# A change to a kernel

A Trainium2 kernel in raw Bass. Each change is traced through the code before it is run; then its result is given, and at the end why.

## The inputs

From the reference program:

~~~python
D_MODEL = 1024
BATCH = 1
SEQ = 512
DEPTH = 1
M_HEADS = 4
M_V_DIM = 128
M_QK_DIM = 64
M_CHUNK = 64
A_HEADS = 8
A_HEAD_DIM = 64
WINDOWS = (128, 512, 2048)
DILATIONS = (1, 4, 16)
ROT_DIM = A_HEAD_DIM // 4
ROPE_THETA = 500000.0
MIX_WIDTH = M_HEADS * M_V_DIM + A_HEADS * A_HEAD_DIM
IN_SPLITS = (M_HEADS * M_QK_DIM, M_HEADS * M_QK_DIM, M_HEADS * M_V_DIM, M_HEADS * M_V_DIM,
             4 * M_HEADS, A_HEADS * A_HEAD_DIM, A_HEADS * A_HEAD_DIM, A_HEADS * A_HEAD_DIM)
IN_COLS = sum(IN_SPLITS)
D_FF = 2816
N_MOD = 9
HALF_STEP = 0.5
EPS = 1e-6
NEG_INF = -1e30
DEPTH_2 = 2
RMS_EPS = 1e-6
LN_EPS = 1e-5
MIX_WIDTH_2 = D_MODEL
POOL_WIDTH = MIX_WIDTH_2 // 2
POOL_WINDOWS = (2, 4, 8, 16)
POOL_GROUPS = len(POOL_WINDOWS)
POOL_GROUP_DIM = POOL_WIDTH // POOL_GROUPS
SSM_WIDTH = MIX_WIDTH_2 - POOL_WIDTH
SSM_GROUP_DIM = 16
SSM_GROUPS = SSM_WIDTH // SSM_GROUP_DIM
SSM_STATE = 64
DT_MIN = 0.001
DT_MAX = 0.1
CONV_CHANNELS = D_MODEL
CONV_KERNEL = 31
def setup_inputs(seed=0):
    out = dict(first_inputs(seed))
    for name, value in second_inputs(seed + 1).items():
        if name != "x":
            out[name + "_2"] = value
    return out
def setup_inputs(seed=0):
    import zlib
    import numpy as np
    out = dict(_drawn_inputs(seed))
    spreads = {}
    factors = {'g_ffn1': 8.0,
     'g_mix': 7.428,
     'g_q': 8.0,
     'g_k': 8.0,
     'g_mh': 64.0,
     'g_ffn2': 8.0,
     'pool_scale_2': 3.244,
     'ssm_log_dt_2': 19.77,
     'ssm_a_re_2': 64.0,
     'ssm_a_im_2': 19.319,
     'ssm_b_re_2': 30.32,
     'ssm_b_im_2': 29.632,
     'ssm_c_re_2': 30.032,
     'ssm_c_im_2': 30.176,
     'conv_b_2': 4.371,
     'conv_ln_g_2': 2.742,
     'conv_ln_b_2': 8.0}
    for name, (base, spread) in spreads.items():
        noise = np.random.default_rng([zlib.crc32(name.encode()), seed]).standard_normal(out[name].shape)
        drawn = base * np.exp(spread * noise) if base else spread * noise
        out[name] = __import__('jax').numpy.asarray(drawn.astype(out[name].dtype))
    for name, factor in factors.items():
        out[name] = (out[name] * factor).astype(out[name].dtype)
    return out
~~~

## The kernel

This version passes the check below. Parts that the changes do not touch are left out, as marked.

~~~python
from contextlib import ExitStack
import numpy as np
import concourse.bass as bass
from concourse import mybir
F32 = mybir.dt.float32
F32R = mybir.dt.float32r
ALU = mybir.AluOpType
ACT = mybir.ActivationFunctionType
P = 128
S = 512
D = 1024
KT = D // P
# ... lines 13 to 15 left out
RING = 4
# ... lines 17 to 29 left out
N_FIN, N_EVEN, N_ODD, N_LAST = 3, 4, 5, 6
# ... lines 31 to 60 left out
    return 6 if kt in TURN_IN_6 else 7
# ... lines 62 to 90 left out
    half = DH // 8
# ... lines 92 to 112 left out
def upto(eng, sem, value):
    if isinstance(value, int) and value <= 0:
        return
    eng.wait_ge(sem, value)
# ... lines 117 to 127 left out
def build_program(nc, a, out):
    ctx = ExitStack()
    with ctx:
        place = [(nc.sbuf_base + 31) // 32 * 32]
        at_of = {}
        def sb(name, shape, dt=F32):
# ... lines 134 to 136 left out
            at_of[name] = off
            return nc.alloc_sbuf_tensor_at(name, shape, dt, offset=off)
# ... lines 139 to 145 left out
        w_hi = sb("w_hi", [P, RING, KT, P], F32R)
        w_lo = sb("w_lo", [P, RING, KT, P], F32R)
        w_in = sb("w_stage", [P, RING, KT, P])
# ... lines 149 to 153 left out
        gs = sb("gs", [P, 3 * KT])
# ... lines 155 to 157 left out
        rs = sb("rs", [P, S])
        sq = sb("sq", [P, 2, S])
        tmp = sb("tmp", [P, 2, S])
        tmp2 = sb("tmp2", [P, 2, S])
        mx = sb("mx", [P, 4, 4 * AH])
# ... lines 163 to 169 stand in the diff
            def put(name, shape, dt=F32):
                off = at_of[name] = at[0]
                at[0] += (4 * int(np.prod(shape[1:])) + 31) // 32 * 32
                assert at[0] <= start + size, (name, at[0] - start - size)
                return nc.alloc_sbuf_tensor_at(name, shape, dt, offset=off)
            return put
        H_AT = at_of["h_hi"]
# ... lines 177 to 187 left out
        put = region(at_of["a_hi"] + KT * S * 4, 3 * S * 4)
# ... lines 189 to 191 left out
        put = region(at_of["a_lo"] + KT * S * 4, 3 * S * 4)
# ... lines 193 to 288 left out
        ps = [ctx.enter_context(nc.psum_tensor(f"ps{i}", [P, S], F32)) for i in range(8)]
        w_loaded = [sem(f"w_loaded{i}") for i in range(RING)]
        w_hi_ready = sem("w_hi_ready")
        w_split = sem("w_split")
        w_used = sem("w_used")
# ... lines 294 to 299 left out
        sq_ready, sq_used, ln_ready, rs_ready = sem("sq_ready"), sem("sq_used"), sem("ln_ready"), sem("rs_ready")
# ... lines 301 to 303 left out
        shift_sum, lead_ready = sem("shift_sum"), sem("lead_ready")
# ... lines 305 to 329 left out
        even_read, ut_done, ut_ready, uc_done, uc_ready = (sem("even_read"), sem("ut_done"), sem("ut_ready"),
# ... lines 331 to 348 left out
        w_gu = [a["w_gu1"][0], a["w_gu2"][0]]
        w_dn = [a["w_down1"][0], a["w_down2"][0]]
        def ada_sum_of(q):
            return ada_acc1[:] if isinstance(q, int) and q == 1 else ada_acc[:]
        def sums_of(q):
            return ps[3] if isinstance(q, int) and q == 0 else ps[7]
        def cols_of(w, at, n=P):
            return w.rearrange("(k p) n -> p k n", p=P)[:, :, bass.ds(at, n)]
# ... lines 357 to 361 left out
        def _(sp):
            sp.wait_ge(zeroed, 1)
            sp.dma_start(rows[C_C:C_C + KT, :], a["c"].rearrange("a (r q) -> (a r) q", q=P)).then_inc(c_in, 16)
            sp.dma_start(ident[:], a["ident"]).then_inc(c_in, 16)
            sp.dma_start(x_rows[:], a["x"][0].rearrange("(t p) d -> p t d", p=P)).then_inc(x_in, 16)
            for name, at, n in ROWS[1:]:
                src = a[name]
                src = src.rearrange("a b -> (a b)") if len(src.shape) == 2 else src
                sp.dma_start(rows[at:at + n, :], src.rearrange("(r q) -> r q", q=P)).then_inc(const_in, 16)
            for name, at in (("g_q", G_Q), ("g_k", G_K)):
                for k in range(2):
                    sp.dma_start(rows[at:at + 1, 64 * k:64 * k + 64], a[name]).then_inc(const_in, 16)
            sp.dma_start(rows[GATE_B:GATE_B + 1, 0:16],
                         a["gate_bias"].rearrange("o g h -> o (g h)")).then_inc(const_in, 16)
            sp.dma_start(rows2[0:72], a["b_ada"][0].rearrange("(r q) -> r q", q=P)).then_inc(const_in, 16)
            def load(i, c, src):
                upto(sp, w_split, i * RING + (c - RING + 1))
                sp.dma_start(w_in[:, c % RING], src).then_inc(w_loaded[c % RING], 16)
            def ffn(n):
                for half in range(2):
                    t0, f0 = T_FFN[n] + half * 3 * HALF, half * HALF
                    for j in range(t0 == 0, 2):
                        load(0, t0 + j, cols_of(w_gu[n], f0 * P + j * FF))
                    if t0 == 0:
                        load(0, t0 + 2, cols_of(w_gu[n], (f0 + 1) * P))
# ... lines 387 to 394 stand in the diff
                        for j in range(4):
                            load(i, t0 + 2 * HALF + j, rows_of(w_dn[n], i * 4 + (f0 + j)))
                    rounds(sp, 0, 2, down)
                    for j in range(8, HALF):
                        load(0, t0 + 2 * HALF + j, rows_of(w_dn[n], f0 + j))
            ffn(0)
            for n, (what, _, at) in enumerate(IN_TILES):
                if what == "gates":
                    sp.wait_ge(w_split, T_MIX - RING + 1)
                    sp.dma_start(w_in[:, T_MIX % RING, :, 0:16], cols_of(a["w_in"][0], at, 16)) \
                        .then_inc(w_loaded[T_MIX % RING], 16)
                else:
                    if n == RING:
                        sp.wait_ge(shift_sum, 2)
                    load(0, T_MIX + n, cols_of(a["w_in"][0], at))
            for n in range(KT):
                load(0, T_OUT + n, cols_of(a["w_out"][0], n * P))
            ffn(1)
            for n in range(EVEN_IN):
                load(0, T_EVEN + n, cols_of(a["even_w_in_2"][0], EVEN_TILES[n] * P))
            for q in range(4):
                sp.wait_ge(w_split, T_GLU + q - RING + 1)
                sp.dma_start(w_in[:, (T_GLU + q) % RING].rearrange("p (k m) q -> p k (m q)", m=2),
                             a["ssm_w_glu_2"][0].rearrange("(k p) n -> p k n", p=P)
                             [:, :, GLU_TILES[q] * 2 * P:(GLU_TILES[q] + 1) * 2 * P]).then_inc(w_loaded[(T_GLU + q) % RING], 16)
            for n in range(KT):
                load(0, T_EOUT + n, cols_of(a["even_w_out_2"][0], n * P))
            for n in range(3 * KT):
                load(0, T_ODD + n, cols_of(a["odd_w_in_2"][0], [D, 0, 2 * D][n % 3] + n // 3 * P))
            for n in range(KT):
                load(0, T_OOUT + n, rows_of(a["odd_w_out_2"][0], n))
            for tt in range(ST):
                for half in (1, 0):
                    sp.wait_ge(out_copied[half], tt + 1)
                    at = slice(half * S, (half + 1) * S)
                    sp.dma_start(out[tt * P:(tt + 1) * P, at], y_rows[:, tt, at]).then_inc(out_stored, 16)
            sp.wait_ge(out_stored, 16 * 2 * ST)
        @block.gpsimd
        def _(pool):
# ... lines 434 to 436 left out
            def ada_load(q, j, kt):
                upto(pool, ada_done, q * KT + (kt - KT + 1))
                pool.dma_start(ada_w[:, kt], a["w_ada"][0][kt * P:(kt + 1) * P, bass.ds(j * D, D)]) \
                    .then_inc(ada_in[kt], 16)
# ... lines 441 to 448 stand in the diff
            pool.wait_ge(prod_ready, 2 * HALF)
            pool.wait_ge(ada_done, 9 * KT)
            pool.memset(vm[:, :, :, P:P + 1], 1.0).then_inc(zeroed, 1)
            for tile, name in ((swap, "swap"), (head_ones, "head_ones")):
                pool.dma_start(tile[:], a[name]).then_inc(mix_const, 16)
            pool.wait_ge(w_used, T_MIX)
# ... lines 455 to 460 left out
            for d in range(4):
                upto(pool, e_ready, 8 * (d - 1))
                for r in range(2):
                    row = d % 2 * 32 + d // 2 * 2 + r
                    pool.dma_start(bm[:, d % 2 * 2 + r], nm_d[row:row + 1, :].to_broadcast([P, S])).then_inc(bm_in[d % 2], 16)
            pool.wait_ge(qk_done, 8)
            pool.dma_start(ln_count[:], a["ln_count"]).then_inc(mix_const, 16)
            def set_up():
# ... lines 469 to 471 left out
                for r in range(2):
# ... lines 473 to 475 left out
                    pool.dma_start(s_ldt[64:80, r:r + 1], by_half(a["ssm_log_dt_2"][0].unsqueeze(1))[r]).then_inc(s5_in, 16)
# ... lines 477 to 541 left out
                def inputs_of(t):
# ... lines 543 to 545 left out
                    pool.nop().then_inc(xm_ready, 1)
# ... lines 547 to 594 left out
            def even_mixer():
# ... lines 596 to 602 left out
                def windows(g):
                    pool.wait_ge(even_read, 6 + 2 * g)
# ... lines 605 to 621 left out
                for kt in range(1, KT - 1):
                    pool.wait_ge(sq_ready, squares(N_EVEN, kt))
                    upto(pool, even_added, kt - 1)
                    pool.tensor_tensor(tmp[:, 0], tmp[:, 0], (sq if kt % 2 else tmp2)[:, 1], ALU.add).then_inc(even_added, 1)
                pool.wait_ge(w_used, T_EVEN)
# ... lines 627 to 638 left out
            def odd_mixer():
                pool.wait_ge(mix_ready, 2 * KT)
                pool.dma_start(cw_rows[:], a["conv_w_2"][0]).then_inc(cw_in, 16)
                pool.dma_start(g_rows[:], a["final_norm_2"].unsqueeze(0).to_broadcast([P, D])).then_inc(pool_in, 16)
# ... lines 643 to 648 left out
                        pool.wait_ge(tap_prod, m + 1)
                        pool.tensor_tensor(pacc[:, t % 2], pacc[:, t % 2], tap_of[m % 4], ALU.add).then_inc(pool_tap, 1)
            set_up()
            even_mixer()
# ... lines 653 to 659 stand in the diff
                act.wait_ge(w_loaded[c % RING], i * 16 + (c // RING + 1) * 16)
                upto(act, w_used, i * RING + (c - RING + 1))
                act.activation(w_hi[:, c % RING], w_in[:, c % RING], ACT.Copy).then_inc(w_hi_ready, 1)
            def square(n, kt):
                if n == 0:
                    upto(act, sq_used, kt - 1)
# ... lines 666 to 671 left out
                act.activation(rs[:] if kt == 0 else sq[:, kt % 2], xT[:, kt], ACT.Square).then_inc(sq_ready, 1)
            def two_squares(kt):
                if kt == 0:
                    act.preload_act_table_set("natural_log_exp_and_others")
                if kt >= 3:
                    act.wait_ge(sq_added, added(N_FIN, kt - 2))
                    act.wait_ge(even_added, kt - 2)
                ring = sq if kt % 2 else tmp2
                act.activation(rs[:] if kt == 0 else ring[:, 0], xT[:, kt], ACT.Square).then_inc(sq_ready, 1)
                act.activation(tmp[:, 0] if kt == 0 else ring[:, 1], xT[:, kt], ACT.Square,
# ... lines 682 to 684 left out
            def norm_rs(n):
                if n == 0:
                    act.preload_act_table_set("natural_log_exp_and_others")
                    act.wait_ge(sq_used, KT)
                else:
                    act.wait_ge(sq_used, SUMMED[n])
                act.activation(rs[:], ps[{0: 0, N_ODD: 3}.get(n, 1)][:], ACT.Ln, bias=eps[:], scale=1.0 / D).then_inc(ln_ready, 1)
                act.wait_ge(ln_ready, n + 1)
                act.activation(rs[:], rs[:], ACT.Exp, scale=-0.5).then_inc(rs_ready, 1)
            def final_and_even_rs():
                act.wait_ge(sq_used, SUMMED[N_FIN])
                act.activation(tmp2[:, 0], ps[0][:], ACT.Ln, bias=eps[:], scale=1.0 / D).then_inc(ln_ready, 1)
                act.wait_ge(ln_ready, N_FIN + 1)
                act.activation(tmp2[:, 1], tmp2[:, 0], ACT.Exp, scale=-1.0).then_inc(fin_chain, 1)
                act.wait_ge(fin_chain, 1)
                act.activation(tmp2[:, 0], tmp2[:, 0], ACT.Exp, scale=-0.5).then_inc(rs_ready, 1)
                act.wait_ge(fin_chain, 2)
                act.activation(tmp2[:, 1], tmp2[:, 1], ACT.Ln, bias=eps[:], scale=1.0 / D).then_inc(ln_ready, 1)
                act.wait_ge(ln_ready, N_EVEN + 1)
                act.activation(tmp2[:, 1], tmp2[:, 1], ACT.Exp, scale=-0.5).then_inc(rs_ready, 1)
            def modulate(m, shift):
                for kt in range(KT):
# ... lines 707 to 709 left out
                    elif m:
                        act.wait_ge(w_used, [None, T_MIX, T_FFN[1]][m] + 1)
                    act.activation(h_hi[:, kt], hn[kt % 4], ACT.Identity, bias=shift[:, kt:kt + 1]) \
                        .then_inc(h_hi_ready, 1)
            def ffn(n, norm_after, aside=None):
                for half in range(2):
                    t0, F0 = T_FFN[n] + half * 3 * HALF, (2 * n + half) * HALF
                    def hidden(i, f):
# ... lines 718 to 720 left out
                        if led:
                            act.wait_ge(lead_ready, [1, 3][n])
                            act.activation(tmp[:, 0], tmp[:, 0], ACT.Silu, bias=rcol[:, 0:1]).then_inc(silu_ready, 1)
                        else:
                            act.wait_ge(w_used, i * 4 + (t0 + 2 * f + 1))
                            act.activation(tmp[:, f % 2], ps[2 * (f % 2)][:], ACT.Silu).then_inc(silu_ready, 1)
                        act.wait_ge(prod_ready, i * 2 + (F0 + f + 1))
                        act.activation(a_hi[:, bass.ds(i * (2 * S) + f * S, S)], tmp2[:, f % 2], ACT.Copy) \
# ... lines 729 to 739 left out
                    if half == 1:
# ... lines 741 to 743 left out
                        for kt in range(KT):
                            act.wait_ge(x_new, X_FFN[n] + KT + kt + 1)
                            if norm_after == N_FIN:
# ... lines 747 to 750 left out
                            else:
                                square(norm_after, kt)
                                scaled_hi(kt, gs[:, KT:2 * KT])
                    hi(0, t1 + 12)
            for kt in range(KT + 1):
                if kt < KT:
                    act.wait_ge(x_t, kt + 1)
                    act.activation(xT[:, kt], ps[kt][:], ACT.Copy).then_inc(x_ready, 1)
                if kt:
                    act.wait_ge(x_ready, kt)
                    square(0, kt - 1)
            norm_rs(0)
            for c in range(1, 3):
                hi(0, c)
            act.wait_ge(mod_ready, 2)
            act.wait_ge(gs_ready, 1)
            modulate(0, sublayer(0)[1])
            ffn(0, 1)
            def take(n, qk, v):
                what, t, _ = IN_TILES[n]
# ... lines 771 to 773 left out
                act.wait_ge(w_used, T_MIX + n + 1)
# ... lines 775 to 778 left out
                elif what in ("aq", "ak"):
                    g_at = G_Q if qk < 4 else G_K
                    upto(act, qk_done, qk - 1)
                    act.activation(tmp[:, qk % 2], bank[:], ACT.Copy, scale=cols[:, g_at:g_at + 1])
                    act.activation(tmp2[:, qk % 2], bank[:], ACT.Square).then_inc(proj_read, 1)
# ... lines 784 to 835 left out
            def head_square(h):
                act.wait_ge(num_ready, COMPLETE[h])
                upto(act, hsum, h)
                act.activation(rs[:], hm[:, h].rearrange("p t q -> p (t q)"), ACT.Square).then_inc(hsq_ready, 1)
# ... lines 840 to 869 left out
            def copy_pt(q):
                if q == 0:
                    act.wait_ge(w_used, T_OUT)
# ... lines 873 to 908 left out
            def even_mixer():
                for n in range(EVEN_IN):
# ... lines 911 to 919 left out
                    elif n < 12 and n % 2 == 0:
                        act.wait_ge(even_read, n + 1)
                        act.activation(zp[(n - 4) // 2], zp[(n - 4) // 2], ACT.Silu).then_inc(z_ready, 1)
                    elif n >= 12:
                        act.wait_ge(even_read, n + 1)
# ... lines 925 to 943 left out
                for q in range(4):
                    hi(0, T_GLU + q + 2)
                    act.wait_ge(w_used, T_GLU + q // 2 * 2 + 2)
                    upto(act, glu_read, q - 1)
                    act.activation(tmp[:, q % 2], ps[[6, 7, 2, 3][q]][:], ACT.Tanh, scale=0.5).then_inc(glu_t, 1)
                    act.wait_ge(gp_ready, q + 1)
                    act.activation(a_hi[:, (4 + q) * S:(5 + q) * S], tmp2[:, q % 2], ACT.Copy).then_inc(mix_hi, 1)
# ... lines 951 to 957 left out
            def odd_mixer():
# ... lines 959 to 961 left out
                for kt in range(KT):
# ... lines 963 to 965 left out
                    else:
                        act.wait_ge(w_used, T_ODD + 2)
                    act.activation(h_hi[:, kt], cv[:, 4 + kt % 4], ACT.Copy).then_inc(h_hi_ready, 1)
                act.wait_ge(odd_read, 1)
                act.activation(tmp[:, 0], tmp[:, 0], ACT.Tanh, scale=0.5).then_inc(odd_read, 1)
                for n in range(1, 3 * KT):
# ... lines 972 to 976 left out
                    if n < 3 * KT - 1:
                        act.wait_ge(w_used, T_ODD + n + 1)
                    t = n // 3
                    if n % 3 == 0:
                        upto(act, g_ready, t - 1)
                        act.activation(tmp[:, t % 2], ps[n % 4][:], ACT.Tanh, scale=0.5).then_inc(odd_read, 1)
# ... lines 983 to 1012 left out
                act.activation(rs[:], lsq[:, 0], ACT.Ln, bias=ln_eps[:]).then_inc(lr_ready, 1)
                act.wait_ge(lr_ready, 3)
                act.activation(rs[:], rs[:], ACT.Exp, scale=-0.5).then_inc(lr_ready, 1)
                for t in range(KT + 1):
# ... lines 1017 to 1026 left out
                    if t == 1:
                        act.wait_ge(w_used, T_ODD + 3 * KT)
# ... lines 1029 to 1071 left out
        def _(dve):
# ... lines 1073 to 1078 left out
            def lo(i, c):
                dve.wait_ge(w_hi_ready, i * RING + (c + 1))
                dve.tensor_tensor(w_lo[:, c % RING], w_in[:, c % RING], w_hi[:, c % RING].bitcast(F32),
                                  ALU.subtract).then_inc(w_split, 1)
            def ada_add(q, kt):
                acc = ada_sum_of(q)
                dve.wait_ge(ada_in[kt], q * 16 + 16)
                if kt == 0:
                    if not (isinstance(q, int) and q < 2):
# ... lines 1088 to 1097 left out
            def scale_cols(sub, g):
                at = (3 * sub + 1) * KT
                dve.scalar_tensor_tensor(gs[:, sub * KT:(sub + 1) * KT], mod[:, at:at + KT], 1.0,
                                         cols[:, g:g + KT], ALU.add, ALU.mult).then_inc(gs_ready, 1)
            def modulate(n, m, scale, shift):
                if m:
                    lo(0, [None, T_MIX, T_FFN[1]][m] + 2)
# ... lines 1105 to 1112 stand in the diff
                                                 ALU.mult, ALU.mult).then_inc(hn_ready, 1)
                    if kt >= 2:
                        j = kt - 2
                        dve.wait_ge(h_hi_ready, H_NORM[m] * KT + j + 1)
                        dve.scalar_tensor_tensor(h_lo[:, j], hn[j % 4], shift[:, j:j + 1],
                                                 h_hi[:, j].bitcast(F32), ALU.add, ALU.subtract).then_inc(h_ready, 1)
            def add_square(n, kt):
                if 1 <= kt < KT - 1:
                    dve.wait_ge(sq_ready, squares(n, kt))
                    acc, src = rs[:], (sq if kt % 2 else tmp2)[:, 0] if n == N_FIN else sq[:, kt % 2]
                    if kt > 1:
                        dve.wait_ge(sq_added, added(n, kt - 1))
                    else:
                        dve.wait_ge(sq_ready, squares(n, 0))
                    dve.tensor_tensor(acc, acc, src, ALU.add).then_inc(sq_added, 1)
            def scaled_lo(m, kt, g):
                dve.wait_ge(h_hi_ready, m * KT + kt + 1)
                dve.scalar_tensor_tensor(h_lo[:, kt], xT[:, kt], g[:, kt:kt + 1], h_hi[:, kt].bitcast(F32),
                                         ALU.mult, ALU.subtract).then_inc(h_ready, 1)
            def ffn(n, sub, ada, aside=None):
                for half in range(2):
                    t0, F0 = T_FFN[n] + half * 3 * HALF, (2 * n + half) * HALF
                    def hidden(i, f, q=None):
                        for j in range(half == 0 and f == 0, 2):
                            lo(i, t0 + 2 * f + 2 + j)
# ... lines 1138 to 1141 left out
                        dve.wait_ge(w_used, i * 4 + (t0 + 2 * f + 2))
                        dve.tensor_tensor(tmp2[:, f % 2], tmp[:, f % 2], ps[2 * (f % 2) + 1][:], ALU.mult) \
# ... lines 1144 to 1146 left out
                        dve.tensor_tensor(a_lo[:, at], tmp2[:, f % 2], a_hi[:, at].bitcast(F32), ALU.subtract) \
# ... lines 1148 to 1171 left out
                    rounds(dve, 0, 2, lambda i: [lo(i, t1 + 2 + j) for j in range(4)])
                    lo(0, t1 + 10)
                    lo(0, t1 + 11)
                    for kt in range(KT):
                        if kt < KT - 1:
                            dve.wait_ge(down_done, (2 * n + half) * (KT - 1) + kt + 1)
                        else:
                            dve.wait_ge(w_used, t1 + HALF)
                        if half:
                            dve.wait_ge(x_new, X_FFN[n] + kt + 1)
                        dve.scalar_tensor_tensor(xT[:, kt], ps[kt][:], gate[:, sub * KT + kt:sub * KT + kt + 1],
                                                 xT[:, kt], ALU.mult, ALU.add).then_inc(x_new, 1)
                        if half and n == 0:
                            add_square(1, kt - 1)
# ... lines 1186 to 1195 stand in the diff
                for kt in range(KT):
                    ada_add(q, kt)
                    if q == 1 and kt == 0:
                        dve.wait_ge(cols_t, 2)
# ... lines 1200 to 1202 left out
                        dve.wait_ge(cols_ready, 2)
                    if q == 1 and kt == 2:
                        ada_col(0, ADA_ORDER[0])
                        dve.wait_ge(mod_ready, 1)
# ... lines 1207 to 1217 stand in the diff
            dve.wait_ge(shift_sum, 1)
            link(dve.tensor_copy(rcol[:, 0:1], ps[7][:, KT:KT + 1]))
            dve.wait_ge(h_ready, (H_NORM[0] + 1) * KT)
            dve.tensor_tensor(tmp[:, 0], ps[4][:], rs[:], ALU.mult).then_inc(lead_ready, 1)
# ... lines 1222 to 1228 left out
            def project_posts():
                for n in range(FIRST + 1):
                    if n < FIRST:
                        what, t, _ = IN_TILES[n]
                        if n:
                            lo(0, T_MIX + n + 2)
                        if what == "gates":
                            dve.wait_ge(w_used, T_MIX + n + 1)
                            dve.wait_ge(shift_sum, 2)
                            dve.tensor_tensor(g16[:], ps[0][0:16, :], rs[0:16, :], ALU.mult).then_inc(lead_ready, 1)
# ... lines 1239 to 1279 left out
            def gates_2():
                dve.wait_ge(lsig, 2)
                dve.scalar_tensor_tensor(lf_g, z_g, 0.0, e_g, ALU.min, ALU.subtract).then_inc(g_chain, 1)
# ... lines 1283 to 1291 left out
                dve.tensor_tensor(gval[:], li_g, f_g, ALU.subtract).then_inc(g_chain, 1)
# ... lines 1293 to 1382 left out
            def head_lo(h):
                dve.wait_ge(mix_hi, h + 1)
                at = slice(h * S, (h + 1) * S)
                dve.tensor_tensor(a_lo[:, at], mo[:, h], a_hi[:, at].bitcast(F32), ALU.subtract).then_inc(mix_ready, 1)
# ... lines 1387 to 1422 left out
            def project_out(t0, gates, norm_after, bank0=1):
                h_at, scale = (H_ODD, cols[:, G_ODD:G_ODD + KT]) if norm_after == N_ODD else (H_LEAD[2], gs[:, 2 * KT:3 * KT])
                for n in range(KT):
                    if t0 + n + 2 < T_END:
                        lo(0, t0 + n + 2)
                    dve.wait_ge(w_used, t0 + n + 1)
# ... lines 1429 to 1443 left out
            def set_up(half, at):
# ... lines 1445 to 1487 left out
                if half == 1 and at < 4:
# ... lines 1489 to 1491 left out
                    dve.wait_ge(sq_used, SUMMED[2])
# ... lines 1493 to 1499 left out
            def even_mixer():
                p1, p2 = (tmp[:, j].rearrange("p (r x) -> p r x", r=2) for j in range(2))
                def states(t):
# ... lines 1503 to 1524 left out
                    dve.nop().then_inc(st_ready, 1)
# ... lines 1526 to 1531 left out
                def y_lo_of(t):
                    dve.wait_ge(yh_ready, t + 1)
                    dve.tensor_tensor(y_lo[:, t], us[:, t], y_hi[:, t].bitcast(F32), ALU.subtract).then_inc(yl_ready, 1)
                def take(n):
                    dve.wait_ge(w_used, T_EVEN + n + 1)
# ... lines 1537 to 1548 left out
                    dve.tensor_tensor(dst, ps[{0: 2, 1: 6}.get(n, n % 2)][:], rs[:], ALU.mult).then_inc(even_read, 1)
                dve.wait_ge(rs_ready, N_FIN + 1)
                dve.wait_ge(fin_chain, 1)
                dve.tensor_tensor(tmp2[:, 1], tmp2[:, 1], ps[1][:], ALU.mult).then_inc(fin_chain, 1)
                lo(0, T_EVEN + 2)
                dve.wait_ge(rs_ready, N_EVEN + 1)
# ... lines 1555 to 1558 left out
                for n in range(GP + 2):
# ... lines 1560 to 1572 left out
                    if n in (7, 9, 11, 13):
                        g = (n - 7) // 2
                        dve.wait_ge(win_ready, g + 1)
                        dve.scalar_tensor_tensor(pv[:, g % 2, 16:], pads[:, g % 2, 16:], 0.5 ** (g + 1),
                                                 pv[:, g % 2, 16:], ALU.mult, ALU.subtract).then_inc(pd_ready, 1)
# ... lines 1578 to 1603 left out
            def odd_mixer():
                lo(0, T_ODD + 2)
                dve.wait_ge(rs_ready, N_ODD + 1)
                for kt in range(KT + 2):
# ... lines 1608 to 1612 left out
                    if kt >= 2:
                        j = kt - 2
                        dve.wait_ge(h_hi_ready, (H_ODD + 1) * KT + j + 1)
                        dve.tensor_tensor(h_lo[:, j], cv[:, 4 + j % 4], h_hi[:, j].bitcast(F32),
                                          ALU.subtract).then_inc(h_ready, 1)
                    if kt == 3:
                        lo(0, T_ODD + 3)
                dve.wait_ge(w_used, T_ODD + 2)
                dve.tensor_tensor(tmp[:, 0], ps[0][:], rs[:], ALU.mult).then_inc(odd_read, 1)
                dve.tensor_tensor(gb[:, 0, TAPS - 1:], ps[1][:], rs[:], ALU.mult).then_inc(pair_read, 1)
# ... lines 1623 to 1663 left out
                for n in range(3 * KT + 3):
# ... lines 1665 to 1677 left out
                    if n % 3 == 1 and 1 < n < 3 * KT:
                        dve.wait_ge(w_used, T_ODD + n + 1)
# ... lines 1680 to 1694 left out
                dve.scalar_tensor_tensor(lsq[:, 0], ps[7][:], 1.0 / D, lsq[:, 0], ALU.mult, ALU.subtract).then_inc(lr_ready, 1)
# ... lines 1696 to 1698 left out
                for t in range(KT + 2):
                    if t < KT:
                        if t >= 2:
                            link(deviate(t))
                        dve.tensor_tensor(cv[:, t], cv[:, t], rs[:], ALU.mult).then_inc(cn_ready, 1)
                    if 1 <= t <= KT:
                        dve.wait_ge(cs_ready, t)
                        dve.tensor_tensor(zo[:, t - 1], tmp[:, (t - 1) % 2], zo[:, t - 1], ALU.mult).then_inc(yo_ready, 1)
# ... lines 1707 to 1714 left out
            dve.wait_ge(shift_sum, 3)
            link(dve.tensor_copy(rcol[:, 0:1], ps[7][:, 0:1]))
            dve.wait_ge(h_ready, (H_NORM[2] + 1) * KT)
            dve.tensor_tensor(tmp[:, 0], ps[0][:], rs[:], ALU.mult).then_inc(lead_ready, 1)
# ... lines 1719 to 1739 left out
        def _(pe):
# ... lines 1741 to 1743 left out
            def norm_sum(n, kt):
                pe.wait_ge(sq_ready, n * KT + kt + 1)
                pe.matmul(ps[0][:], ones[:], sq[:, kt % 2], start=(kt == 0), stop=(kt == KT - 1)) \
                    .then_inc(sq_used, 1)
            def norm_total(n, bank, acc):
                if n == N_EVEN:
                    pe.wait_ge(even_added, KT - 2)
                else:
                    pe.wait_ge(sq_added, added(n, KT - 2))
                pe.wait_ge(sq_ready, squares(n, KT - 1))
                pe.matmul(ps[bank][:], ones[:], acc, start=True, stop=False)
                return pe.matmul(ps[bank][:], ones[:], sq[:, 0 if n == N_FIN else (KT - 1) % 2], start=False, stop=True)
# ... lines 1756 to 1762 left out
            def three(bank, slot, k, rhs_hi, rhs_lo, start, stop):
                pe.matmul(bank, w_hi[:, slot, k], rhs_hi, start=start, stop=False, skip_group_check=True)
                pe.matmul(bank, w_hi[:, slot, k], rhs_lo, start=False, stop=False, skip_group_check=True)
                return pe.matmul(bank, w_lo[:, slot, k], rhs_hi, start=False, stop=stop, skip_group_check=True)
            def project(i, c, bank):
                pe.wait_ge(w_split, i * RING + (c + 1))
                for k in range(KT):
                    mm = three(ps[bank][:], c % RING, k, h_hi[:, k], h_lo[:, k], k == 0, k == KT - 1)
                mm.then_inc(w_used, 1)
            def lead(m, c, shift, n_out=P):
                pe.wait_ge(w_split, c + 1)
                for k in range(KT):
                    if k == 3:
                        norm_total(m, 1, rs[:]).then_inc(sq_used, 1)
                    pe.wait_ge(h_ready, H_LEAD[m] * KT + k + 1)
                    mm = three(ps[0][:], c % RING, k, h_hi[:, k], h_lo[:, k], k == 0, k == KT - 1)
                    mm.then_inc(pair_read if k < KT - 1 else w_used, 1)
                for k in range(KT):
                    mm = pe.matmul(ps[7][0:n_out, 0:1], w_in[:, c % RING, k, 0:n_out], shift[:, k:k + 1],
                                   start=(k == 0), stop=(k == KT - 1))
                mm.then_inc(shift_sum, 1)
            def first_lead():
                pe.wait_ge(w_split, 1)
                pe.wait_ge(x_ready, KT)
                pe.wait_ge(cols_ready, 2)
                for k in range(KT):
# ... lines 1789 to 1803 stand in the diff
                            pe.matmul(ps[bank0 + j][:], w[:, (c + j) % RING, k], h_hi[:, k], start=(k == 0 and w is w_hi),
                                      stop=False, skip_group_check=True)
                    pe.wait_ge(h_ready, h_from + k + 1)
                    for j in range(2):
                        mm = pe.matmul(ps[bank0 + j][:], w_hi[:, (c + j) % RING, k], h_lo[:, k], start=False,
                                       stop=(k == KT - 1), skip_group_check=True)
                        if k == KT - 1:
                            mm.then_inc(w_used, 1)
            def ffn(n, norm_before, norm_after, ada, aside=None):
                for half in range(2):
                    t0, F0 = T_FFN[n] + half * 3 * HALF, (2 * n + half) * HALF
                    before = X_FFN[n]
                    def hidden(i, f):
                        if half == 0 and f == 1 and isinstance(i, int) and i == 0:
# ... lines 1818 to 1845 left out
                    for j in range(8):
                        pe.wait_ge(w_split, t1 + j + 1)
# ... lines 1848 to 1857 left out
                        mm.then_inc(w_used, 1)
                    pe.wait_ge(w_split, t1 + HALF)
                    pe.wait_ge(a_ready, F0 + HALF)
                    for kt in range(KT):
                        for j in range(8, HALF):
                            mm = three(ps[kt][:], (t1 + j) % RING, kt, a_hi[:, j * S:(j + 1) * S],
                                       a_lo[:, j * S:(j + 1) * S], False, j == HALF - 1)
                            if kt == KT - 1:
                                mm.then_inc(w_used, 1)
# ... lines 1867 to 1920 left out
            def mlstm():
# ... lines 1922 to 1948 left out
                def parts_of_tiles(first):
                    for j in range(first, first + PER_STEP // 2):
                        m, k = divmod(j, KT)
                        n = FIRST + m
                        if k == 0:
                            pe.wait_ge(w_split, T_MIX + n + 1)
                            pe.wait_ge(proj_read, n - 2)
                        mm = three(ps[n % 2][:], (T_MIX + n) % RING, k, h_hi[:, k], h_lo[:, k], k == 0, k == KT - 1)
                        if k == KT - 1:
                            mm.then_inc(w_used, 1)
# ... lines 1959 to 1965 left out
                for i in range(MSTEPS):
                    parts_of_tiles(i * PER_STEP)
                    for m in ends_at(i - 1):
                        if m < 8:
                            pe.wait_ge(proj_read, FIRST + m)
                            upto(pe, qk_rs, 2 * m - 1)
                            pe.matmul(ps[2][:], swap[:], tmp[:, m % 2], start=True, stop=True).then_inc(qk_rot, 1)
# ... lines 1973 to 1983 left out
                    for m in ends_at(i - 1):
                        if m < 8:
                            pe.wait_ge(rot_read, m + 1)
                            pe.matmul(ps[2][:], head_ones[:], tmp2[:, m % 2], start=True, stop=True).then_inc(qk_sum, 1)
# ... lines 1988 to 2046 left out
            def part_of_out(n, ks):
                pe.wait_ge(w_split, T_OUT + n + 1)
# ... lines 2049 to 2052 left out
                if KT - 1 in ks:
                    mm.then_inc(w_used, 1)
            def project_out(t0, due, x_before, norm_after, bank0=1):
                if norm_after == N_ODD:
                    for part in (range(KT - 1), [KT - 1]):
                        for n in range(2):
                            pe.wait_ge(w_split, t0 + n + 1)
# ... lines 2060 to 2063 left out
                            if k == KT - 1:
                                mm.then_inc(w_used, 1)
# ... lines 2066 to 2069 left out
                for n in range(2, KT):
                    c = t0 + n
                    pe.wait_ge(w_split, c + 1)
# ... lines 2073 to 2077 left out
                    mm.then_inc(w_used, 1)
# ... lines 2079 to 2106 left out
            def even_mixer():
                def rows_by_chunk(t):
                    pe.wait_ge(even_read, t + 1)
# ... lines 2110 to 2157 left out
                for n in range(EVEN_IN):
                    if n in (4, 6, 8, 10):
                        inputs((n - 4) // 2)
                    if n in (7, 9, 11, 13):
                        outputs((n - 7) // 2)
                    if n in (8, 10, 12, 14):
                        columns_back((n - 8) // 2)
                    if n == 0:
# ... lines 2166 to 2182 stand in the diff
                        chunk_columns(n - 3)
                    if 2 <= n < 6:
                        rows_by_chunk(n - 2)
                    if n in (8, 10, 12, 14):
# ... lines 2187 to 2191 left out
                for q in range(4):
                    c = T_GLU + q
                    pe.wait_ge(w_split, c + 1)
                    for m in range(2):
                        bank = ps[[4, 6, 0, 2][q] + m][:]
                        for k in range(4):
                            if q == 0:
                                pe.wait_ge(yh_ready, k + 1)
                            pe.matmul(bank, w_hi[:, c % RING, 2 * k + m], y_hi[:, k], start=(k == 0), stop=False)
                            pe.matmul(bank, w_lo[:, c % RING, 2 * k + m], y_hi[:, k], start=False, stop=False)
                        for k in range(4):
                            if q == 0:
                                pe.wait_ge(yl_ready, k + 1)
                            mm = pe.matmul(bank, w_hi[:, c % RING, 2 * k + m], y_lo[:, k], start=False, stop=(k == 3))
                    mm.then_inc(w_used, 1)
            def odd_mixer():
# ... lines 2208 to 2232 left out
                pe.wait_ge(w_split, T_ODD + 2)
                for k in range(KT):
                    pe.wait_ge(h_ready, H_ODD * KT + k + 1)
                    if k == 3:
                        pe.wait_ge(x_new, X_EVEN + KT)
                        norm_total(N_ODD, 3, rs[:]).then_inc(sq_used, 1)
                    for j in range(2):
                        mm = three(ps[j][:], (T_ODD + j) % RING, k, h_hi[:, k], h_lo[:, k], k == 0, k == KT - 1)
                        if k == KT - 1:
                            mm.then_inc(w_used, 1)
# ... lines 2243 to 2248 left out
                for n in range(2, 3 * KT - 1):
                    upto(pe, odd_read, n - 2 - (n - 1) // 3)
                    upto(pe, g_ready, (n - 4 + 2) // 3)
                    if n == 2:
                        pe.wait_ge(w_split, T_ODD + n + 1)
# ... lines 2254 to 2256 left out
                        mm.then_inc(w_used, 1)
# ... lines 2258 to 2284 left out
            def project_out_by_rows(t0, mixed):
# ... lines 2286 to 2294 left out
                pe.wait_ge(w_split, t0 + 1)
# ... lines 2296 to 2306 left out
                mm.then_inc(w_used, 1)
                for j in range(1, KT - 3):
                    pe.wait_ge(w_split, t0 + j + 1)
# ... lines 2310 to 2312 left out
                    mm.then_inc(w_used, 1)
                pe.wait_ge(w_split, t0 + KT)
# ... lines 2315 to 2347 left out
~~~

## The check

Each version is built for the chip and then run in the instruction-level simulator with its race detector on. The run must end, and the outputs must be finite and agree with the reference within bounds. A version can fail by a data race, a semaphore race, a deadlock, NaN or inf, wrong values, a read of memory that it has not written, or a refusal by the build. The simulator fills memory that was never written with NaN and refuses most reads of bytes that still belong to an earlier tile.

## Change 1, to the kernel above

~~~diff
--- before.py
+++ after.py
@@ -163,7 +163,8 @@
         gg = sb("gg", [P, KT])
         rcol = sb("rcol", [P, ST])
         hn = [tmp[:, 0], tmp[:, 1], tmp2[:, 0], tmp2[:, 1]]
-        w_s = tmp2[:].rearrange("p r (k q) -> p (r k) q", q=P)
+        w_raw = nc.alloc_sbuf_tensor_at("w_raw", [P, KT, P], F32, offset=at_of["w_lo"])
+        w_s = nc.alloc_sbuf_tensor_at("w_s", [P, KT, P], F32, offset=at_of["w_hi"])
         arena = place[0]
         def region(start, size):
             at = [start]
@@ -387,8 +388,8 @@
                         sp.wait_ge(ada_done, 2 * KT - 2)
                     def pair_of_hidden(i):
                         for j in range(t0 == 0 and isinstance(i, int), 4):
-                            if half == 0 and isinstance(i, int) and j == 2:
-                                sp.wait_ge(shift_sum, [1, 3][n])
+                            if n == 1 and isinstance(i, int) and j == 2:
+                                sp.wait_ge(shift_sum, 3)
                             load(i, t0 + 2 + j, cols_of(w_gu[n], i * (2 * P) + (f0 + 1 + j // 2) * P + j % 2 * FF))
                     rounds(sp, 0, HALF // 2, pair_of_hidden, peel=(half == 0))
                     def down(i):
@@ -441,8 +442,9 @@
             for q in range(2):
                 for kt in range(KT):
                     ada_load(q, ADA_ORDER[q], kt)
-            for c in range(3):
-                pool.wait_ge(w_loaded[c], 16)
+            for c in range(1, 3):
+                pool.wait_ge(w_hi_ready, c + 1)
+                pool.tensor_tensor(w_lo[:, c], w_in[:, c], w_hi[:, c].bitcast(F32), ALU.subtract).then_inc(w_split, 1)
             with pool.Fori(2, 9) as j:
                 for kt in range(KT):
                     ada_load(j, j, kt)
@@ -653,7 +655,7 @@
             odd_mixer()
         @block.scalar
         def _(act):
-            act.dma_start(w_in[:, 0], cols_of(w_gu[0], 0)).then_inc(w_loaded[0], 16)
+            act.dma_start(w_raw[:], cols_of(w_gu[0], 0)).then_inc(w_loaded[0], 16)
             act.wait_ge(cols_t, 1)
             act.activation(cs[:], ps[7][:, 0:KT], ACT.Silu).then_inc(silu_c, 1)
             def hi(i, c):
@@ -1105,8 +1107,6 @@
                 dve.wait_ge(rs_ready, n + 1)
                 for kt in range(KT + 2):
                     if kt < KT:
-                        if m == 0 and kt == 2:
-                            dve.wait_ge(w_used, 1)
                         if kt >= 4:
                             dve.wait_ge(h_ready, H_NORM[m] * KT + kt - 3)
                         dve.scalar_tensor_tensor(hn[kt % 4], xT[:, kt], scale[:, kt:kt + 1], rs[:],
@@ -1186,10 +1186,13 @@
                             if kt:
                                 scaled_lo(H_LEAD[1], kt - 1, gs[:, KT:2 * KT])
                         if half and n == 1 and kt:
-                            add_square(N_FIN, kt - 1)
+                            if kt < KT - 1:
+                                add_square(N_FIN, kt - 1)
                             scaled_lo(H_EVEN, kt - 1, gg)
                     if half:
                         scaled_lo(*[(H_LEAD[1], KT - 1, gs[:, KT:2 * KT]), (H_EVEN, KT - 1, gg)][n])
+                    if half and n == 1:
+                        add_square(N_FIN, KT - 2)
                     lo(0, t1 + 12)
             dve.wait_ge(silu_c, 1)
             for q in range(2):
@@ -1207,11 +1210,9 @@
                         scale_cols(0, G_FFN1)
                         dve.wait_ge(gs_ready, 1)
                         dve.wait_ge(w_loaded[0], 16)
-                        dve.tensor_tensor(w_s, w_in[:, 0], gs[:, 0:KT].unsqueeze(2).to_broadcast([P, KT, P]),
+                        dve.tensor_tensor(w_s[:], w_raw[:], gs[:, 0:KT].unsqueeze(2).to_broadcast([P, KT, P]),
                                           ALU.mult).then_inc(w_split, 1)
                         dve.nop().then_inc(w_hi_ready, 1)
-            lo(0, 1)
-            lo(0, 2)
             ada_col(1, ADA_ORDER[1])
             dve.wait_ge(mod_ready, 2)
             modulate(0, 0, *sublayer(0))
@@ -1789,15 +1790,18 @@
                     mm = pe.matmul(ps[4][:], w_s[:, k], xT[:, k], start=(k == 0), stop=(k == KT - 1))
                 mm.then_inc(w_used, 1)
                 ada_reduce(1)
+            def shift_of_first():
                 pe.wait_ge(mod_ready, 2)
                 shift = sublayer(0)[1]
                 for k in range(KT):
-                    mm = pe.matmul(ps[7][:, KT:KT + 1], w_in[:, 0, k], shift[:, k:k + 1],
+                    mm = pe.matmul(ps[7][:, KT:KT + 1], w_raw[:, k], shift[:, k:k + 1],
                                    start=(k == 0), stop=(k == KT - 1))
                 mm.then_inc(shift_sum, 1)
             def project_pair(c, h_from, bank0=0):
                 pe.wait_ge(w_split, c + 2)
                 for k in range(KT):
+                    if c == 1 and k == 4:
+                        shift_of_first()
                     pe.wait_ge(h_hi_ready, h_from + k + 1)
                     for j in range(2):
                         for w in (w_hi, w_lo):
@@ -2166,17 +2170,17 @@
                         pe.wait_ge(w_split, T_EVEN + 1)
                         for k in range(KT):
                             pe.wait_ge(h_ready, H_EVEN * KT + k + 1)
-                            if k == 6:
-                                norm_total(N_FIN, 0, rs[:])
-                                norm_total(N_EVEN, 1, tmp[:, 0]).then_inc(sq_used, 1)
                             mm = three(ps[2][:], T_EVEN % RING, k, h_hi[:, k], h_lo[:, k], k == 0, k == KT - 1)
                         mm.then_inc(w_used, 1)
+                        norm_total(N_FIN, 0, rs[:])
+                        norm_total(N_EVEN, 1, tmp[:, 0]).then_inc(sq_used, 1)
                     if n == 1:
                         project(0, T_EVEN + 1, 6)
                     if n == 2:
                         pe.wait_ge(ln_ready, N_FIN + 1)
                         pe.wait_ge(fin_chain, 2)
-                    upto(pe, even_read, n - 1)
+                    if n >= 4:
+                        upto(pe, even_read, n - 1)
                     if n >= 2:
                         project(0, T_EVEN + n, n % 2)
                     if 3 <= n < 7:
~~~

### Trace

1. The hunks in order:
 - Allocation: `w_raw` is placed at `w_lo`'s offset and `w_s` at `w_hi`'s. Both are [P, 8, 128] fp32, 4096 bytes per partition, which is slot 0 of each ring. `w_s` no longer lies in `tmp2`.
 - SP: the `shift_sum` wait before j == 2 now applies only to n == 1.
 - Pool: the waits on `w_loaded[0..2]` go. Pool now computes `w_lo` for c = 1, 2 behind `w_hi_ready` >= c+1 and increments `w_split`.
 - Act: the first DMA targets `w_raw`, still on `w_loaded[0]`.
 - DVE `modulate`: the `w_used` >= 1 wait goes.
 - DVE `ffn`: the last `add_square(N_FIN, 6)` comes after `scaled_lo`.
 - DVE start: `w_s[:]` is computed from `w_raw`; `lo(0, 1)` and `lo(0, 2)` go.
 - PE: the shift matmul becomes `shift_of_first`, called in `project_pair` at c == 1, k == 4.
 - PE even mixer: the norm totals follow the k loop, and the `even_read` wait starts at n = 4.

2. Does anything overwrite `w_s` in `w_hi` slot 0 early? The next writer is `hi(0, 4)`, which does `upto(act, w_used, 1)`. `first_lead` raises `w_used` on its last matmul reading `w_s`. The Trainium skill's TensorE page says matmuls complete in program order, so the earlier reads are finished too. Closed by that wait.

3. Does anything overwrite `w_raw` in `w_lo` slot 0 early? The writer is `lo(0, 4)` on DVE. DVE runs `modulate(0, 0, ...)`, then `dve.wait_ge(shift_sum, 1)`, and only later the `hidden` tiles. `shift_sum` rises on the last matmul that reads `w_raw`. Closed.

4. Can moving the shift matmul hang? PE needs `h_hi_ready` and `h_ready` for k = 0..3 and `mod_ready` 2 before it. `modulate` on DVE supplies these before DVE waits on `shift_sum`, and `mod_ready` 2 comes from `ada_col(1, ...)` before that. `ada_reduce(1)` remains in `first_lead`, ahead of `project_pair`. No cycle appears in the printed lines.

5. SP: `load(0, 4)` writes `w_in[:, 0]`, which no longer holds tile 0, so dropping the `shift_sum` wait removes no data protection there. `load(0, 5)` wants `w_split` >= 2 and rewrites slot 1, which Pool reads for c = 1; step 11 counts that.

6. `modulate`: the removed `w_used` wait protected `tmp2` while it held `w_s`. `hn[2]` and `hn[3]` still lie in `tmp2`, but `w_s` does not, so nothing is exposed by that removal.

7. Pool subtract legality: all operands are in SBUF with partition start 0, and the form matches the old DVE `lo`. Pool does not touch PSUM here, so its bar from PSUM does not apply.

8. What can satisfy Pool's first wait? Before the change, DVE executed the `w_s` multiply (`w_split` -> 1), the nop (`w_hi_ready` +1), and then `lo(0, 1)` waiting for 2. DVE was the only engine raising `w_split` at the start, so value 1 meant `w_s`. Now `w_hi_ready` has three early increments: DVE's nop, and Act's `hi(0, 1)` and `hi(0, 2)`. For c = 1, Pool waits for 2. The sets reaching 2 are {nop, hi1} and {hi1, hi2}. For c = 2 it waits for 3, which needs all three. Either set includes hi1, so Pool's own data is ready. The question is whether {hi1, hi2} can come before the nop.

9. Act's order: copies and squares of `xT`, `norm_rs(0)` (waiting `sq_used` KT), `hi(0, 1)`, `hi(0, 2)`. Each `hi` waits only for `w_loaded[c]` >= 16, since its `w_used` threshold is negative. `load(0, 1)` and `load(0, 2)` have no positive `w_split` threshold. Nothing printed in this chain waits for DVE's `w_s`; Act's `mod_ready` and `gs_ready` waits come after both `hi` calls. DVE's nop follows `mod_ready` 1, `gs_ready` 1 and part of the q = 1 ada accumulation, a long chain of DMAs and reductions.

10. Does Pool's own position order it after the nop? Its last earlier wait is in `ada_load(1, kt=7)`: `ada_done` >= 8 + 0 = 8. That covers the eight adds of q = 0. DVE forms `w_s` during q = 1, after kt == 2 at least in part. So Pool can reach its new wait before `w_s` exists. The PE main sequence placing `norm_sum(0, ...)` relative to `first_lead` is left out. The printed `square(0, kt)` needs `sq_used` kt - 1, so several sums must precede `x_ready` 8 and thus `first_lead`; the last few are not shown.

11. The effect on `w_split`: with `w_hi_ready` = 2 from {hi1, hi2}, Pool writes `w_lo` slot 1 and raises `w_split` to 1. `first_lead` has `pe.wait_ge(w_split, 1)`, meant for `w_s`, and then reads `w_s[:, k]`. Pool's increment meets it while DVE may not have written `w_s`. `load(0, 4)` also waits for 1, but only behind `ada_done` >= 14, which DVE reaches after its wait on `w_loaded[0]` and the `w_s` multiply. For the data, higher values survive: 2 always includes c = 1, because Pool is ordered and DVE gives only one, so `load(0, 5)` overwrites nothing unread; 3 includes all, so `project_pair(1, ...)` is safe.

12. Last hunks: `add_square(N_FIN, 6)` keeps its place in the accumulation, after squares 1..5. PE's totals still wait for `sq_added` and `even_added`. At n = 2 the matmul into bank 0 is behind `ln_ready` >= 4, after the Ln read of `ps[0]`. At n = 3 bank 1 is behind `fin_chain` 2, after DVE's read of `ps[1]`. Tiles 0 and 1 use banks 2 and 6, and `rows_by_chunk` at n = 2 and 3 waits for `even_read` 1 and 2. The omitted helper lines decide the rest; no fault shows.

13. The buffer moves and the tail reordering close. The weak point is the two-engine increment of `w_split` and the three increments behind Pool's `w_hi_ready` >= 2: on the printed lines different increments can meet both that wait and `first_lead`'s wait for 1. A data race on `w_s` would follow from it, but the ambiguous semaphore waits come first. The forecast is a semaphore race, with the omitted PE ordering the remaining doubt.

Verdict before the run: it fails with a semaphore race (chance of passing: 27 in 100).

### Result

The version failed with a semaphore race.

~~~text
SemaphoreRace: Pool (I-853) waits for semaphore $104 w_hi_ready >= 2, which can be met by Activation (I-1728) (incremented it to 1), Activation (I-1730) (incremented it to 2) and also by Activation (I-1728) (incremented it to 1), DVE (I-3783) (incremented it to 3): on hardware the wait may pass after either.
~~~

## Why change 1 failed

Another version passed the same check. Against the failing version:

~~~diff
--- before.py
+++ after.py
@@ -762,6 +762,8 @@
                     act.wait_ge(x_ready, kt)
                     square(0, kt - 1)
             norm_rs(0)
+            act.wait_ge(w_split, 1)
+            act.nop().then_inc(w_hi_ready, 1)
             for c in range(1, 3):
                 hi(0, c)
             act.wait_ge(mod_ready, 2)
@@ -1212,7 +1214,6 @@
                         dve.wait_ge(w_loaded[0], 16)
                         dve.tensor_tensor(w_s[:], w_raw[:], gs[:, 0:KT].unsqueeze(2).to_broadcast([P, KT, P]),
                                           ALU.mult).then_inc(w_split, 1)
-                        dve.nop().then_inc(w_hi_ready, 1)
             ada_col(1, ADA_ORDER[1])
             dve.wait_ge(mod_ready, 2)
             modulate(0, 0, *sublayer(0))
~~~

Three early increments raise `w_hi_ready`: `hi(0, 1)` and `hi(0, 2)` on Activation, and `dve.nop().then_inc(w_hi_ready, 1)` behind the `w_s` multiply on DVE. Nothing orders the nop against the two `hi` calls. Pool's new loop waits for `w_hi_ready` >= c + 1. At c = 1 the value 2 can come from both `hi` calls or from one `hi` and the nop. The message names exactly these two sets, with Pool as the waiter.

The rule comes from the message: different increments must not be able to meet one wait. Before the change DVE issued the nop itself ahead of `lo(0, 1)`, so its own wait for 2 always stood behind the nop.

The repair drops the DVE nop and puts the first increment on Activation, after `act.wait_ge(w_split, 1)` and ahead of `hi(0, 1)`. Values 1, 2 and 3 then come from one engine in order, and Pool cannot raise `w_split` before `w_s` is written. That cures the order.

A chip could be harmed. Both sets include `hi(0, 1)`, so Pool's data is safe, but on the early set Pool's increment can make `w_split` 1 and meet `pe.wait_ge(w_split, 1)`, and PE may read `w_s` unwritten. Whether timing reaches this was not run.

The trace in hindsight. The forecast was right. Step 8 decided it by listing the three increments and the sets that reach 2, which the message repeats; steps 9 and 10 supplied the missing order. Step 8 is false in "The sets reaching 2 are {nop, hi1} and {hi1, hi2}" only if hi2 could precede hi1; Activation issues them in order, so it stands. One detail of step 4 is false: `h_hi_ready` is raised by `modulate` on Activation, not on DVE, which raises `h_ready`; the step's conclusion stands. Step 10 left the PE order of the norm sums open; the result settles that nothing there orders the nop ahead. Step 11's hazard on `w_split` 1 was not reported, and the passing version closes it, since Pool's first increment now follows `w_s`. Step 12 rested partly on left-out lines.

To carry over. When a wait moves to another engine, list every increment of its semaphore and check that those the old engine issued itself, in program order before the wait, are still ordered ahead of it, or else after it or after the increments that it counts, or that its value needs every increment not so ordered, as 3 does here.
